# A change to a kernel

A Trainium2 kernel in Tile. Each change is traced through the code before it is run; then its result is given, and at the end why.

## The inputs

From the reference program:

~~~python
D_MODEL = 1024
BATCH = 1
SEQ = 256
DEPTH = 2
N_MEM = 256
HEAD_DIM = 64
MIX_WIDTH = D_MODEL
MEM_HEADS = 4
MEM_WIDTH = MEM_HEADS * HEAD_DIM
MAIN_WIDTH = MIX_WIDTH - MEM_WIDTH
SB_HEADS = MAIN_WIDTH // HEAD_DIM
CONV_WIDTH = 3
D_FF = -(-8 * D_MODEL // (3 * 256)) * 256
N_A_LAYERS = DEPTH // 2
N_B_LAYERS = DEPTH - N_A_LAYERS
BLOCK_Q = 128
EPS = 1e-6
CHUNK = 64
N_META = 16
Q_BLOCK = 128
N_MIXERS = 3
NEG_INF = -1e30
REL_BUCKETS = 32
REL_MAX_DIST = 128
REL_HEADS = 16
D_FF_2 = 2816
A_HEADS = 8
A_HD = 64
A_VD = 2 * A_HD
B_HEADS = 16
B_Q_RANK = 256
B_KV_RANK = 256
B_VD = 64
IDX_HEADS = 8
IDX_DIM = 64
TOPK_MAX = 256
C_Q_HEADS = 16
C_KV_HEADS = 2
C_GROUP = C_Q_HEADS // C_KV_HEADS
C_HD = 64
WINDOW = 128
WINDOW_CHUNKS = -(-WINDOW // CHUNK)
C_BEHIND = WINDOW_CHUNKS * CHUNK
_drawn_inputs = setup_inputs
def setup_inputs(seed=0):
    out = dict(first_inputs(seed))
    for name, value in second_inputs(seed + 1).items():
        if name != "x":
            out[name + "_2"] = value
    return out
def setup_inputs(seed=0):
    import zlib
    import numpy as np
    out = dict(_drawn_inputs(seed))
    spreads = {}
    factors = {'kv_norm': 2.742, 'mem_norm': 5.979, 'b_q_norm_2': 8.0}
    for name, (base, spread) in spreads.items():
        noise = np.random.default_rng([zlib.crc32(name.encode()), seed]).standard_normal(out[name].shape)
        drawn = base * np.exp(spread * noise) if base else spread * noise
        out[name] = __import__('jax').numpy.asarray(drawn.astype(out[name].dtype))
    for name, factor in factors.items():
        out[name] = (out[name] * factor).astype(out[name].dtype)
    return out
~~~

## The kernel

This version passes the check below. Parts that the changes do not touch are left out, as marked.

~~~python
from contextlib import ExitStack
import concourse.bass as bass
import concourse.tile as tile
from concourse import mybir
F32 = mybir.dt.float32
F32R = mybir.dt.float32r
AF = mybir.ActivationFunctionType
ALU = mybir.AluOpType
AX = mybir.AxisListType
PSUM = bass.MemoryType.PSUM
P = 128
S = 256
NM = 16
T = S + NM
D = 1024
KD = 8
# ... lines 17 to 19 left out
PAIRS = 6
EPS = 1e-6
LAM_INIT = 0.8 - 0.6 * 1.0
NBKT = 32
RELW = 2 * T - 1
ROW = RELW + 1
BIG = 1e30
HUGE = 3e38
TOPK = 64
PIECE = 1024
# ... lines 30 to 43 left out
def stream_plan():
    plan = []
    def put(name, n, cols, first=0, piece=PIECE):
        plan.extend((name, i, cols, piece) for i in range(first, first + n))
    def ffn(i):
        put(f"gu{i}", KF, 2048)
        put(f"wd{i}", 11, 2048)
    def wo(i):
        n = len(WO_FIRST[i])
        put(f"wo{i}", 4, 2 * n * P, piece=n * P)
        put(f"wo{i}b", 1, (KD - n) * D, piece=(KD - n) * P)
    put("a_in", 3, 2048)
    put("mkv0", 2, 2048)
    put("a_in", 7, 2048, 3)
    put("mkv1", 2, 2048)
    wo(0)
    ffn(0)
    for name, i in MIX1:
        put(name, 1, 2048, i)
    wo(1)
    ffn(1)
    ffn(2)
    put("aw", 12, 2048)
# ... lines 67 to 79 stand in the diff
class Net:
    def __init__(self, ctx, tc, a, out):
        self.ctx, self.tc, self.nc, self.a, self.out = ctx, tc, tc.nc, a, out
        self.uid = 0
        self.plan = stream_plan()
        self.pieces = [(i, x) for i, (_, _, c, n) in enumerate(self.plan) for x in range(0, c, n)]
        self.nraw, self.look = 3, 4
        self.pos = 0
        self.raws, self.parts = {}, {}
        self.dma_at = self.split_at = 0
    def pool(self, name, bufs=1, space=None, ctx=None, **kw):
        if space is not None:
            kw["space"] = space
        return (ctx or self.ctx).enter_context(self.tc.tile_pool(name=name, bufs=bufs, **kw))
    def nm(self, s):
        self.uid += 1
        return f"{s}_{self.uid}"
    def t(self, pool, shape, tag, dt=F32, bufs=None):
        return pool.tile(shape, dt, tag=tag, name=self.nm(tag), bufs=bufs)
    def banks(self, **tags):
        assert sum(tags.values()) <= 8
        self.psctx.close()
        self.ps = self.pool(self.nm("ps"), 1, PSUM, ctx=self.psctx, reuse_waits="tile")
        self.ps_tags = tags
    def bank(self, tag="mm"):
        return self.ps.tile([P, 512], F32, tag=tag, name=self.nm(tag), bufs=self.ps_tags[tag])
    def _dma(self, upto):
        while self.dma_at < min(upto, len(self.plan)):
            i = self.dma_at
            name, j, c, _ = self.plan[i]
# ... lines 110 to 129 left out
    def take(self, name, k):
        i = self.pos
        chunk = self.pieces[i][0]
        assert self.plan[chunk][0] == name, (self.plan[chunk], name)
        self._split(i + 1)
        self._dma(chunk + self.nraw)
        h, l, c = self.parts.pop(i)
        self.pos += 1
        return tuple(x[:, :c].rearrange("p (k m) -> p k m", k=k) for x in (h, l))
    def ahead(self):
        self._split(self.pos + self.look)
    def mm3(self, out, w, x, first, last, chk=False):
        mm = self.nc.tensor.matmul
        wh, wl = w
        xh, xl = x
        mm(out, wh, xh, start=first, stop=False, skip_group_check=chk)
        mm(out, wh, xl, start=False, stop=False, skip_group_check=chk)
        mm(out, wl, xh, start=False, stop=last, skip_group_check=chk)
    def split_act(self, h, l, src):
        self.nc.scalar.copy(h, src)
        self.nc.vector.tensor_tensor(l, src, h.bitcast(F32), ALU.subtract)
    def split_scaled(self, h, l, src, col):
        self.nc.scalar.activation(h, src, AF.Copy, scale=col)
        self.nc.vector.scalar_tensor_tensor(l, src, col, h.bitcast(F32), ALU.mult, ALU.subtract)
    def g(self, name, i=0, rows=P):
        o = GOFF[name] + i
        return self.gains[:rows, o : o + 1]
    def exp_ln(self):
        self.tc.keep_in_program_order(self.nc.scalar.preload_act_table_set("natural_log_exp_and_others"))
    def rsq(self, out, src, n, tmp=None, pool=False):
# ... lines 160 to 167 stand in the diff
        nc.scalar.activation(t, t, AF.Exp, scale=-0.5)
        if pool:
            tt = nc.gpsimd.tensor_tensor
            tt(u, u, t, ALU.mult)
            tt(u, u, t, ALU.mult)
            tt(u, u, t, ALU.mult)
            nc.vector.scalar_tensor_tensor(out, t, 1.5, u, ALU.mult, ALU.add)
        else:
            stt = nc.vector.scalar_tensor_tensor
            stt(u, src, n * EPS, t, ALU.add, ALU.mult)
            stt(u, u, -0.5 / n, t, ALU.mult, ALU.mult)
            stt(out, u, 1.5, t, ALU.add, ALU.mult)
    def sumsq(self, src, cols, eng=None):
        nc = self.nc
        n = len(src)
        acc = None
        for k in range(n):
            sq = self.t(self.p_ev, [P, T], "sq")
            nc.scalar.activation(sq[:, :cols], src[k], AF.Square)
            if acc is None:
                acc = sq
# ... lines 189 to 198 left out
    def y_tile(self, pool=None, cols=T):
        return tuple(self.t(pool or self.p_x, [P, KD, cols], "x" + c, F32R) for c in "hl")
# ... lines 201 to 205 left out
    def dense(self, name, x, cols, c0=0, first_phase=False, order=None, m_n=2, ps=("mm", "mm")):
        order = order or list(range(KD))
        xs = [(x[0][:, k, c0 : c0 + cols], x[1][:, k, c0 : c0 + cols]) for k in range(KD)]
        ws, banks = [], []
        cut = KD - 1 if first_phase else KD
        for m in range(m_n):
            ws.append(self.take(name, KD))
            banks.append(self.bank(ps[m]))
            self.over_k(banks[m][:, :cols], ws[m], xs, order, 0, cut)
        for m in range(m_n):
            self.over_k(banks[m][:, :cols], ws[m], xs, order, cut, KD)
        return banks
# ... lines 218 to 221 left out
    def token_major(self, name, x, rc, dst):
        ws = [self.take(name, 4) for _ in range(2)]
        for tt in range(2):
# ... lines 225 to 229 left out
            vh, vl = dst(tt)
            self.split_scaled(vh, vl, b[:, :S], rc[:, tt : tt + 1])
    def ffn(self, i, xp, r, cols, res, res_scale):
        nc = self.nc
        with ExitStack() as ctx:
# ... lines 235 to 247 left out
            for j in range(KF):
                banks = self.dense(f"gu{i}", xp, cols, first_phase=j == 0, ps=("mm", "z"))
# ... lines 250 to 271 left out
    def out_proj(self, i, y, cols, res):
        name, first = f"wo{i}", WO_FIRST[i]
        for order in (first, [k for k in range(KD) if k not in first]):
            n = len(order)
            for m in range(KD):
                w = self.take(name, n)
                bank = self.bank()
# ... lines 279 to 283 left out
    def run(self, upto=99):
# ... lines 285 to 288 left out
        self.banks(mm=3, z=3, o=2)
# ... lines 290 to 293 left out
        self.p_sm = self.pool("sm", 4)
# ... lines 295 to 303 left out
        self.ident = const.tile([P, P], F32, name="ident")
        self.ones = const.tile([P, P], F32, name="ones")
# ... lines 306 to 313 left out
        self.one = const.tile([P, 1], F32, name="one")
# ... lines 315 to 354 left out
    def row_scale(self, src, cols):
        ss = self.sumsq(src, cols)
# ... lines 357 to 359 left out
    def block_ffn(self, i, res, cols, gain, scale):
        xp = self.norm_in(res, cols, gain)
        r = self.row_scale(res, cols)
        self.ffn(i, xp, r, cols, res, scale)
    def mem_side(self, i, mx, r_row, r_col, pk, tag):
# ... lines 365 to 367 left out
        banks = self.dense(f"mkv{i}", mx, S)
# ... lines 369 to 373 left out
        vh = self.t(pk, [P, 2, S], tag + "vh", F32R)
        vl = self.t(pk, [P, 2, S], tag + "vl", F32R)
# ... lines 376 to 378 left out
    def pad_pairs(self, vh, vl, src, col, rows=P):
        s4 = src.rearrange("p (a e d) -> p a e d", e=2, d=64)
        for e in range(2):
            o = slice(192 * e, 192 * e + 64)
            if col is None:
                self.split_act(vh[:, :, o], vl[:, :, o], s4[:, :, e])
            else:
                self.split_scaled(vh[:, :, o], vl[:, :, o], s4[:, :, e], col)
    def cols_of(self, r_row, dst):
        b = self.bank("o")
        for tt in range(2):
            self.nc.tensor.transpose(b[:, tt * P : (tt + 1) * P], r_row[:, tt * P : (tt + 1) * P], self.ident)
        self.nc.vector.tensor_copy(dst, b[:, : 2 * P].rearrange("p (a b) -> p a b", a=2)[:, :, 0])
    def mem_pair(self, qm, mk, mv, p, y, pt, nb=2):
# ... lines 393 to 429 left out
    def pair_out(self, y, k, o):
        for e in range(2):
            r = slice(64 * e, 64 * e + 64)
            self.split_act(y[0][r, k, :S], y[1][r, k, :S], o[r, e * S : (e + 1) * S])
# ... lines 434 to 444 left out
    def block1_mix0(self, Xr):
# ... lines 446 to 448 left out
        with ExitStack() as ctx:
            pt = self.pool("mix0", 2, ctx=ctx)
            p1 = self.pool("mix0s", 1, ctx=ctx)
            xp = self.y_tile()
            ss = self.bank("o")
            for k in range(KD):
                self.split_scaled(xp[0][:, k, :S], xp[1][:, k, :S], Xr[k], self.g("mix0", k))
                sq = self.t(pt, [P, S], "sq0", bufs=4)
# ... lines 457 to 460 left out
            qh = self.t(p1, [P, 2, S], "qmh", F32R)
            ql = self.t(p1, [P, 2, S], "qml", F32R)
            banks = self.dense("a_in", xp, S)
# ... lines 464 to 485 left out
            for c in range(1, 10):
# ... lines 487 to 494 left out
                if c == 2:
# ... lines 496 to 500 left out
                    ss = self.sumsq(mems, S)
# ... lines 502 to 511 left out
    def block1_mix1(self, Xr):
        nc = self.nc
        with ExitStack() as ctx:
            pt = self.pool("mix1", 2, ctx=ctx)
            p1 = self.pool("mix1s", 1, ctx=ctx)
# ... lines 517 to 524 left out
            vh = self.t(p1, [P, 2, PAIRS, P], "vh", F32R)
            vl = self.t(p1, [P, 2, PAIRS, P], "vl", F32R)
# ... lines 527 to 531 left out
            def pair(p, q):
                avs = []
                for e in range(2):
                    rows = slice(e * 64, e * 64 + 64)
# ... lines 536 to 548 left out
                    mm = nc.tensor.matmul
# ... lines 550 to 575 left out
            def values(c):
                self.token_major("vsh", xk, rc, lambda tt: tuple(
                    v[:, tt, 2 * c : 2 * c + 2].rearrange("p a b -> p (a b)") for v in (vh, vl)))
                self.ahead()
# ... lines 580 to 606 left out
    def rel_table(self, pool):
# ... lines 608 to 612 left out
        nrb = self.t(pool, [NBKT, 16], "nrb", bufs=1)
        nc.vector.tensor_scalar(nrb, rb, -1.0, None, ALU.mult)
        t = self.rel_t
        for lo, hi in ((0, 512), (512, RELW)):
            b = self.bank("o")
            nc.tensor.matmul(b[:16, : hi - lo], nrb, oh[:, lo:hi], start=True, stop=True)
            nc.vector.tensor_copy(t[:, lo:hi], b[:16, : hi - lo])
        self.scr = self.tc.dram_tile([16, P, ROW], F32, name="scr")
        self.todo = list(range(16))
    def background(self):
        if self.todo:
            h = self.todo.pop(0)
            src = self.rel_t[h : h + 1, None, :].to_broadcast([1, P, RELW])
            self.nc.sync.dma_start(self.scr[h : h + 1, :, :RELW], src)
    def bias_tile(self, pool, h, meta):
        nc = self.nc
        b = self.t(pool, [P, 432], "nb")
        base = self.scr[h : h + 1, 0, 0:1]
        off = base.offset
        jobs = [(P, 127, T, 0), (P, 255, 144, T)] + ([(NM, T - 1, NM, 416)] if meta else [])
        for rows, c, n, at in jobs:
# ... lines 634 to 639 stand in the diff
        Xf = [X[:, k, :] for k in range(KD)]
        ss1 = self.sumsq(Xr, S)
        r1 = self.t(self.p_sm1(), [P, T], "r1")
        nc.vector.memset(r1[:, :NM], 1.0)
        self.rsq(r1[:, NM:], ss1[:, :S], D)
        for k in range(KD):
            nc.scalar.activation(Xr[k], Xr[k], AF.Copy, scale=self.g("fin", k))
        xp = self.norm_in(Xf, T, "l1_0")
        ss2 = self.sumsq(Xf, T)
        R = self.t(self.p_sm1(), [P, T], "R")
        nc.vector.tensor_tensor(R, ss2[:, :T], r1, ALU.mult)
        nc.vector.tensor_tensor(R, R, r1, ALU.mult)
        self.rsq(R, R, D)
        nc.vector.tensor_tensor(R, R, r1, ALU.mult)
        for k in range(KD):
            nc.gpsimd.tensor_tensor(Xr[k], Xr[k], r1[:, NM:], ALU.mult)
        self.ffn(2, xp, R, T, Xf, 0.5)
# ... lines 657 to 660 left out
    def diff_mix(self, X, Xf):
        nc, a = self.nc, self.a
        NH, LAG = 8, 2
        self.banks(mm=2, s=2, t=1, n=1, o=2)
        with ExitStack() as ctx:
            pt = self.pool("dif", 2, ctx=ctx)
            p1 = self.pool("difs", 1, ctx=ctx)
            pb = self.pool("difb", 2 * LAG + 2, ctx=ctx)
            xp = self.norm_in(Xf, T, "lm_0")
            R = self.row_scale(Xf, T)
# ... lines 671 to 690 left out
            def head_norm(x, gcol, tag):
                sq = self.t(pt, [P, T], tag + "sq", bufs=1)
                nc.scalar.activation(sq, x, AF.Square)
                ss = self.bank("n")
# ... lines 695 to 702 left out
            def prep(h):
                xs = []
                for bank in self.dense("aw", xp, T, first_phase=h == 0):
                    x = self.t(pt, [P, T], f"hx{len(xs)}")
                    nc.vector.tensor_tensor(x, bank[:, :T], R, ALU.mult)
                    xs.append(x)
                self.ahead()
                (v,) = self.dense("aw", xp, T, m_n=1)
                vx = self.t(pt, [P, T], "vx", bufs=1)
                nc.scalar.copy(vx, v[:, :T])
                self.ahead()
                nbs = []
                for m in range(2):
                    nb = self.bias_tile(pb, m * NH + h, True)
                    nc.gpsimd.memset(nb[:64, T - 64 : T], BIG)
                    nc.gpsimd.memset(nb[:64, 416 - 64 : 416], BIG)
                    nbs.append(nb)
                qs = head_norm(xs[0], gq, "q")
                ks = head_norm(xs[1], self.g("ak"), "k")
                b = self.bank("n")
                vs = tuple(self.t(pt, [P, 3, P], "v" + c, F32R, bufs=LAG + 1) for c in "hl")
                b3 = b[:, :384].rearrange("p (a b) -> p a b", a=3)
                for i, n in ((0, P), (1, P), (2, NM)):
                    nc.tensor.transpose(b3[:n, i], vx[:, i * P : i * P + n], self.ident)
                for i, n in ((0, P), (1, P), (2, NM)):
                    self.split_scaled(vs[0][:n, i], vs[1][:n, i], b3[:n, i], Rc[:n, i : i + 1])
                return qs, ks, vs, nbs
            def attend(h, qs, ks, vs, nbs):
                pm = []
                for m in range(2):
                    rows = slice(m * 64, m * 64 + 64)
# ... lines 734 to 737 left out
                    L = self.t(pt, [P, 432], f"L{m}")
                    st = self.t(self.p_sm, [P, 6], f"st{m}")
# ... lines 740 to 743 left out
                    for i, (qc, n, at, r) in enumerate(SEGS):
                        nc.scalar.activation(L[:r, at : at + n], L[:r, at : at + n], AF.Exp, scale=-1.0,
                                             bias=st[:r, i : i + 1], accum_out=st[:r, 3 + i : 4 + i])
                    nc.vector.reciprocal(st[:, 3:5], st[:, 3:5])
                    nc.vector.reciprocal(st[:NM, 5:6], st[:NM, 5:6])
                    if m:
                        nc.vector.tensor_scalar(st[:, 3:5], st[:, 3:5], nlam, None, ALU.mult)
                        nc.vector.tensor_scalar(st[:NM, 5:6], st[:NM, 5:6], nlam[:NM], None, ALU.mult)
                    else:
                        for i, (qc, n, at, r) in enumerate(SEGS):
                            c = slice(at, at + n)
                            nc.gpsimd.tensor_tensor(L[:r, c], L[:r, c], st[:r, 3 + i : 4 + i].to_broadcast([r, n]), ALU.mult)
                    pm.append((L, st))
                (L0, s0), (L1, s1) = pm
                for i, (qc, n, at, r) in enumerate(SEGS):
                    c = slice(at, at + n)
                    nc.vector.scalar_tensor_tensor(L0[:r, c], L1[:r, c], s1[:r, 3 + i : 4 + i], L0[:r, c], ALU.mult, ALU.add)
                b1, b2 = self.bank("t"), self.bank("o")
                pT = self.probs_t(L0, pt, b1, b2[:, T:], True)
                o = b2
                self.apply_v(o, NM, pT, lambda i, n: (vs[0][:n, i], vs[1][:n, i]), True, True, meta=True)
                sq = self.t(pt, [P, T], "osq", bufs=1)
                nc.scalar.activation(sq, o[:, :T], AF.Square)
                ss = b1
                nc.tensor.matmul(ss[:, :T], self.ones, sq, start=True, stop=True)
                self.rsq(sq, ss[:, :T], P, tmp=(pt, "o"))
                nc.vector.scalar_tensor_tensor(sq, o[:, :T], gs, sq, ALU.mult, ALU.mult)
# ... lines 771 to 779 stand in the diff
        nc = self.nc
        tr = nc.tensor.transpose
        tr(b1[:, :P], L[:, T : T + P], self.ident)
        tr(b1[:, P : 2 * P], L[:, :P], self.ident)
        tr(b1[:, 2 * P : 3 * P], L[:, P : 2 * P], self.ident)
        tr(b1[:NM, 3 * P : 4 * P], L[:, 2 * P : T], self.ident)
        tr(b2[:NM, :P], L[:, T + P : T + P + NM], self.ident)
        w2 = P
        if meta:
            tr(b2[:NM, P : P + NM], L[:NM, 416:432], self.ident[:NM, :NM])
            w2 += NM
        h1 = self.t(pt, [P, 4 * P], "pTh", F32R)
        l1 = self.t(pt, [P, 4 * P], "pTl", F32R)
        h2 = self.t(pt, [NM, P + NM], "pRh", F32R)
        l2 = self.t(pt, [NM, P + NM], "pRl", F32R)
        self.split_act(h1[:, : 3 * P], l1[:, : 3 * P], b1[:, : 3 * P])
        self.split_act(h1[:NM, 3 * P :], l1[:NM, 3 * P :], b1[:NM, 3 * P :])
        self.split_act(h2[:, :w2], l2[:, :w2], b2[:NM, :w2])
        return (h1, l1), (h2, l2)
    def apply_v(self, o, c0, pT, v, first, last, meta=False):
        (h1, l1), (h2, l2) = pT
        a, b = slice(c0, c0 + P), slice(c0 + P, c0 + 2 * P)
        m = self.mm3
        m(o[:, c0 : c0 + S], v(0, P), (h1[:, :S], l1[:, :S]), first, False, chk=True)
        m(o[:, b], v(1, P), (h1[:, S : S + P], l1[:, S : S + P]), False, False, chk=True)
        m(o[:, b], v(2, NM), (h1[:NM, S + P :], l1[:NM, S + P :]), False, False, chk=True)
        m(o[:, a], v(1, NM), (h2[:, :P], l2[:, :P]), False, last and not meta, chk=True)
        if meta:
# ... lines 808 to 864 stand in the diff
                self.mm3(bw[:8, :S], (w[0][:, k], w[1][:, k]), (xp[0][:, k, NM:], xp[1][:, k, NM:]), k == 0, k == KD - 1)
# ... lines 866 to 876 stand in the diff
                b = self.bank()
                for k in range(2):
                    c = slice(m * P, (m + 1) * P)
# ... lines 880 to 896 stand in the diff
                    else:
# ... lines 898 to 995 stand in the diff
    half, exact = NBKT // 2, NBKT // 4
    rel = np.arange(-(T - 1), T)
    n = np.abs(rel)
    ratio = np.log(np.maximum(n, 1).astype(np.float32) / np.float32(exact)).astype(np.float32)
    large = exact + (ratio / np.float32(math.log(128 / exact)) * np.float32(half - exact)).astype(np.int32)
    large = np.minimum(large, half - 1)
    return np.where(rel > 0, half, 0) + np.where(n < exact, n, large)
def layout(inputs):
    import numpy as np
    x = {k: np.asarray(v) for k, v in inputs.items()}
    f32 = np.float32
    out = {}
    def fm(a):
        t, d = a.shape
        return np.ascontiguousarray(a.T.reshape(d // P, P, t).transpose(1, 0, 2))
# ... lines 1011 to 1013 left out
    def pieces(name, ps, per):
        out[name] = np.stack([np.concatenate(ps[i : i + per], axis=1) for i in range(0, len(ps), per)])
    def chunks(name, w, order=None, width=P, per=2):
        n = w.shape[1] // width
        order = range(n) if order is None else order
        pieces(name, [chunk(w[:, j * width : (j + 1) * width], width) for j in order], per)
    def wo(i, w):
        first = WO_FIRST[i]
        for name, ks, per in ((f"wo{i}", first, 2), (f"wo{i}b", [k for k in range(KD) if k not in first], KD)):
            rows = np.concatenate([w[k * P : (k + 1) * P] for k in ks])
# ... lines 1024 to 1036 left out
    chunks("a_in", a_in, order)
# ... lines 1038 to 1043 left out
        ffn(2 + 2 * i, x["ffn1_wi_2"][i][:, :FF], x["ffn1_wi_2"][i][:, FF:], x["ffn1_wo_2"][i])
        ffn(3 + 2 * i, x["ffn2_wi_2"][i][:, :FF], x["ffn2_wi_2"][i][:, FF:], x["ffn2_wo_2"][i])
        wo(2 + i, x["w_out_2"][i])
    kv = x["w_kv_shared"]
    chunks("ksh", kv[:, :768])
    chunks("vsh", kv[:, 768:], width=2 * P, per=1)
    chunks("b_in", x["b_in"][0])
    order = []
    for h in range(8):
        order += [h, 8 + h, 16 + h]
# ... lines 1054 to 1066 stand in the diff
    qk = x["a_qk_norm_2"][0]
    cols = {
        "mem": col(x["mem_norm"]), "mix0": col(x["mix_norm"][0]), "mix1": col(x["mix_norm"][1]),
        "kv": col(x["kv_norm"]), "ffn0": col(x["ffn_norm"][0]), "ffn1": col(x["ffn_norm"][1]),
        "fin": col(x["final_norm"]),
        "l1_0": col(x["ln_ffn1_2"][0]), "l1_1": col(x["ln_ffn1_2"][1]),
        "lm_0": col(x["ln_mix_2"][0]), "lm_1": col(x["ln_mix_2"][1]),
        "l2_0": col(x["ln_ffn2_2"][0]), "l2_1": col(x["ln_ffn2_2"][1]),
        "conv": np.concatenate([col(x["conv_w"][0][j]) for j in range(3)], axis=1),
        "aq": np.concatenate([qk[0], qk[0]])[:, None], "ak": np.concatenate([qk[1], qk[1]])[:, None],
        "sub": col(x["a_subln_2"][0]),
        "cq": col(x["b_latent_norm_2"][0][0]), "ckv": col(x["b_latent_norm_2"][0][1]),
        "bq": col(x["b_q_norm_2"][0]),
    }
    out["gains"] = np.concatenate([cols[n] for n, _ in GAINS], axis=1)
# ... lines 1082 to 1084 left out
    out["cident"] = np.eye(P, dtype=f32)
    blk = np.zeros((P, P), f32)
    blk[:64, :64] = blk[64:, 64:] = 1
    out["cblk"] = blk
    out["ctri"] = np.where(np.arange(P)[:, None] >= np.arange(P)[None, :], -1, 0).astype(f32)
    oh = np.zeros((NBKT, RELW), f32)
    oh[_rel_buckets(), np.arange(RELW)] = 1
    out["coh"] = oh
    return {k: np.ascontiguousarray(v) for k, v in out.items()}
def build(nc, tc, aps, out, upto=99):
    with ExitStack() as ctx:
        Net(ctx, tc, aps, out).run(upto)
def kernel(**inputs):
    import numpy as _np
    import concourse.bacc as _bacc
    import concourse.tile as _tile
    from concourse import mybir as _mybir
    from concourse.bass_utils import run_bass_kernel_spmd as _run
    lay = layout(inputs)
    nc = _bacc.Bacc("TRN2", target_bir_lowering=False, num_devices=1)
    arrays, aps = {}, {}
    for name, arr in lay.items():
# ... lines 1107 to 1113 stand in the diff
    return _np.ascontiguousarray(got.transpose(2, 1, 0).reshape(1, S, D))
~~~

## The check

Each version is built for the chip and then run in the instruction-level simulator with its race detector on. The run must end, and the outputs must be finite and agree with the reference within bounds. A version can fail by a data race, a semaphore race, a deadlock, NaN or inf, wrong values, a read of memory that it has not written, or a refusal by the build. The simulator fills memory that was never written with NaN and refuses most reads of bytes that still belong to an earlier tile. Tile gives a tile its slot at its first write; tiles of one tag take their slots in the order in which the code first writes them, while other ready work may be reordered; a deadlock over slots is found when the kernel is built.

## Change 1, to the kernel above

~~~diff
--- before.py
+++ after.py
@@ -67,13 +67,17 @@
     wo(2)
     ffn(3)
     ffn(4)
-    put("bw", 2, 2048)
-    put("bw2", 1, 1024)
+    put("bw", 1, 2048)
+    put("bwi", 1, 1024)
     put("bwx", 1, 64)
     put("uqi", 1, 1024)
-    for i in range(4):
+    put("bw2", 1, 2048)
+    put("uq", 1, 1024)
+    put("uv", 1, 512)
+    put("uq", 1, 1024, 1)
+    for i in range(1, 4):
         put("uv", 1, 512, i)
-        put("uq", 1, 2048, i)
+        put("uq", 2, 1024, 2 * i)
     wo(3)
     ffn(5)
     return plan
@@ -160,8 +164,9 @@
         nc = self.nc
         rows, cols = out.shape
         p, tag = tmp or (self.p_ev, "")
-        t = self.t(p, [P, T], tag + "nr", bufs=1)[:rows, :cols]
-        u = self.t(p, [P, T], tag + "nr2", bufs=1)[:rows, :cols]
+        w = cols if tmp else T
+        t = self.t(p, [P, w], tag + "nr", bufs=1)[:rows, :cols]
+        u = self.t(p, [P, w], tag + "nr2", bufs=1)[:rows, :cols]
         nc.scalar.activation(t, src, AF.Ln, scale=1.0 / n, bias=self.eps[:rows])
         if pool:
             nc.scalar.activation(u, src, AF.Identity, scale=-0.5 / n, bias=self.neps[:rows])
@@ -634,6 +639,13 @@
             src = bass.AP(base.tensor, off + c, [[ROW - 1, rows], [1, n]])
             nc.sync.dma_start(b[:rows, at : at + n], src)
         return b
+    def dsa_bias(self, pool, h, W, bufs):
+        b = self.t(pool, [P, W], "nb", bufs=bufs)
+        base = self.scr[h : h + 1, 0, 0:1]
+        for at, c, n in ((0, T - 1, P), (P, T - 1 - NM, NM), (W - T, T - 1 - NM - P, T)):
+            src = bass.AP(base.tensor, base.offset + c, [[ROW - 1, P], [1, n]])
+            self.nc.sync.dma_start(b[:, at : at + n], src)
+        return b
     def boundary_ffn(self, X):
         nc = self.nc
         Xr = [X[:, k, NM:] for k in range(KD)]
@@ -771,9 +783,9 @@
                 self.split_act(y[0][:, h], y[1][:, h], sq)
             st = [prep(h) for h in range(LAG)]
             for h in range(NH):
-                attend(h, *st[h])
                 if h + LAG < NH:
                     st.append(prep(h + LAG))
+                attend(h, *st[h])
             self.out_proj(2, y, T, Xf)
         self.banks(mm=3, z=3, o=2)
     def probs_t(self, L, pt, b1, b2, meta):
@@ -808,57 +820,53 @@
             m(o[:, :NM], v(0, NM), (h2[:, P:], l2[:, P:]), False, last, chk=True)
     def dsa_mix(self, X, Xr, Xf):
         nc, a = self.nc, self.a
+        NH, LAG = 16, 3
+        self.banks(mm=2, s=2, b=1, n=1, o=2)
         with ExitStack() as ctx:
             p1 = self.pool("dsas", 1, ctx=ctx)
             stage = ctx.enter_context(ExitStack())
-            pa = self.pool("dsaa", 1, ctx=stage)
+            pa = self.pool("dsaa", 1, ctx=stage, reuse_waits="tile")
             xp = self.norm_in(Xf, T, "lm_1")
             R = self.row_scale(Xf, T)
             gk = p1.tile([P, 2], F32, name="gk")
             nc.vector.tensor_tensor(gk, self.gains[:, GOFF["ckv"] : GOFF["ckv"] + 2],
                                     self.gains[:, GOFF["bq"] : GOFF["bq"] + 2], ALU.mult)
-            nc.vector.tensor_scalar(gk, gk, -0.0625, None, ALU.mult)
-            def latent(banks, c0, cols):
+            nc.vector.tensor_scalar(gk, gk, -16.0, None, ALU.mult)
+            def latent(banks, c0, cols, pool):
                 xs = []
                 for b in banks:
-                    x = self.t(pa, [P, T], self.nm("lat"))[:, :cols]
+                    x = self.t(pool, [P, T], self.nm("lat"))[:, :cols]
                     nc.vector.tensor_tensor(x, b[:, :cols], R[:, c0:], ALU.mult)
                     xs.append(x)
                 ss = self.sumsq(xs, cols)
-                r = self.t(pa, [P, T], self.nm("latr"))[:, :cols]
+                r = self.t(pool, [P, T], self.nm("latr"))[:, :cols]
                 self.rsq(r, ss[:, :cols], 256)
                 return xs, r
-            def two(name):
-                return (self.t(p1, [P, 2, T], name + "h", F32R), self.t(p1, [P, 2, T], name + "l", F32R))
-            def scaled(dst, k, x, g, r, cols):
+            def two(name, cols):
+                return tuple(self.t(p1, [P, 2, cols], name + c, F32R) for c in "hl")
+            def scaled(dst, k, c0, x, g, r, cols):
                 t = self.t(self.p_ev, [P, T], "ea")[:, :cols]
                 nc.vector.scalar_tensor_tensor(t, x, g, r, ALU.mult, ALU.mult)
-                self.split_act(dst[0][:, k, :cols], dst[1][:, k, :cols], t)
-            cq, ckv, ckg = two("cq"), two("ckv"), two("ckg")
+                self.split_act(dst[0][:, k, c0 : c0 + cols], dst[1][:, k, c0 : c0 + cols], t)
+            cq, ckv, ckg = two("cq", S), two("ckv", 32 + T), two("ckg", P + T)
             bq = self.dense("bw", xp, S, c0=NM, first_phase=True)
             self.ahead()
-            xs, r = latent(bq, NM, S)
+            xs, r = latent(bq, NM, S, pa)
             for k in range(2):
-                scaled(cq, k, xs[k], self.g("cq", k), r, S)
-            bi = self.dense("bw", xp, T)
+                scaled(cq, k, 0, xs[k], self.g("cq", k), r, S)
+            (bi,) = self.dense("bwi", xp, T, m_n=1)
             self.ahead()
             ki = self.t(pa, [P, T], "ki")
-            nc.vector.tensor_tensor(ki, bi[0][:, :T], R, ALU.mult)
+            nc.vector.tensor_tensor(ki, bi[:, :T], R, ALU.mult)
             kq = self.t(pa, [P, T], "kq")
             nc.scalar.activation(kq, ki, AF.Square)
-            ssk = self.bank("o")
+            ssk = self.bank("n")
             nc.tensor.matmul(ssk[:, :T], self.blk, kq, start=True, stop=True)
             self.rsq(kq, ssk[:, :T], 64)
             kih = self.t(pa, [P, T], "kih", F32R)
             kil = self.t(pa, [P, T], "kil", F32R)
             nc.vector.scalar_tensor_tensor(ki, ki, 0.125, kq, ALU.mult, ALU.mult)
             self.split_act(kih, kil, ki)
-            bk = self.dense("bw2", xp, T, m_n=1)
-            self.ahead()
-            xs, r = latent([bi[1], bk[0]], 0, T)
-            for k in range(2):
-                scaled(ckv, k, xs[k], self.g("ckv", k), r, T)
-                scaled(ckg, k, xs[k], gk[:, k : k + 1], r, T)
             w = self.take("bwx", KD)
             bw = self.bank()
             for k in range(KD):
@@ -866,11 +874,6 @@
             self.ahead()
             wi = p1.tile([8, S], F32, name="wi")
             nc.vector.scalar_tensor_tensor(wi, bw[:8, :S], 8.0 ** -0.5, R[:8, NM:], ALU.mult, ALU.mult)
-            bt = self.bank("o")
-            for tt in range(2):
-                nc.tensor.transpose(bt[:, tt * 8 : tt * 8 + 8], wi[:, tt * P : (tt + 1) * P], self.ident[:8, :8])
-            wc = p1.tile([P, 2, 8], F32, name="wc")
-            nc.vector.tensor_copy(wc, bt[:, :16].rearrange("p (a b) -> p a b", a=2))
             qi = (self.t(pa, [P, 4, S], "qih", F32R), self.t(pa, [P, 4, S], "qil", F32R))
             w = self.take("uqi", 2)
             for m in range(4):
@@ -880,17 +883,24 @@
                     self.mm3(b[:, :S], (w[0][:, k, c], w[1][:, k, c]), (cq[0][:, k, :S], cq[1][:, k, :S]), k == 0, k == 1)
                 self.split_act(qi[0][:, m], qi[1][:, m], b[:, :S])
             self.ahead()
-            segs = [(slice(P, S), T, 0, 1), (slice(0, P), NM + P, T, 0)]
-            sc = self.t(pa, [P, 416], "sc")
+            bt = self.bank("n")
+            for tt in range(2):
+                nc.tensor.transpose(bt[:, tt * 8 : tt * 8 + 8], wi[:, tt * P : (tt + 1) * P], self.ident[:8, :8])
+            wc = p1.tile([P, 2, 8], F32, name="wc")
+            nc.vector.tensor_copy(wc, bt[:, :16].rearrange("p (a b) -> p a b", a=2))
+            isegs = [(slice(P, S), T, 0, 1), (slice(0, P), NM + P, T, 0)]
+            W = NM + P + NM + T
+            segs = [(slice(0, P), 0, NM + P, slice(0, NM + P), 0), (slice(P, S), P, T, slice(NM + P + NM, W), 1)]
+            sc = self.t(p1, [P, 416], "sc")
             for h in range(8):
                 rows = slice((h % 2) * 64, (h % 2) * 64 + 64)
-                s = self.bank("o")
-                for qc, n, at, tt in segs:
+                s = self.bank("s")
+                for qc, n, at, tt in isegs:
                     self.mm3(s[:, at : at + n], (qi[0][rows, h // 2, qc], qi[1][rows, h // 2, qc]),
                              (kih[rows, :n], kil[rows, :n]), True, True)
-                rl = self.t(pa, [P, 416], f"rl{h % 2}")
+                rl = self.t(pa, [P, 416], "rl", bufs=2)
                 nc.scalar.activation(rl, s[:, :416], AF.Relu)
-                for qc, n, at, tt in segs:
+                for qc, n, at, tt in isegs:
                     c = slice(at, at + n)
                     if h == 0:
                         nc.vector.tensor_scalar(sc[:, c], rl[:, c], wc[:, tt, h : h + 1], None, ALU.mult)
@@ -898,98 +908,150 @@
                         nc.vector.scalar_tensor_tensor(sc[:, c], rl[:, c], wc[:, tt, h : h + 1], sc[:, c], ALU.mult, ALU.add)
             nc.vector.memset(sc[:64, T - 64 : T], -BIG)
             nc.vector.memset(sc[:64, 416 - 64 : 416], -BIG)
-            wk = self.t(pa, [P, 416], "wk")
-            src = sc
-            for it in range(TOPK // 8):
-                for qc, n, at, tt in segs:
-                    c = slice(at, at + n)
-                    m8 = self.t(self.p_sm, [P, 8], f"m8{tt}")
-                    nc.vector.max(m8, src[:, c])
-                    nc.vector.match_replace(wk[:, c], m8, src[:, c], -HUGE)
-                src = wk
-            msk = self.t(p1, [P, 416], "msk")
-            nc.vector.tensor_tensor(msk, wk, sc, ALU.is_equal)
-            nc.vector.tensor_scalar(msk, msk, BIG, None, ALU.mult)
+            wk = self.t(p1, [P, 416], "wk")
+            msk = self.t(p1, [P, W], "msk")
+            nc.gpsimd.memset(msk[:, NM + P : NM + P + NM], 0.0)
+            def top_rounds(lo, hi):
+                for it in range(lo, hi):
+                    src = wk if it else sc
+                    for qc, n, at, tt in isegs:
+                        c = slice(at, at + n)
+                        m8 = self.t(self.p_sm, [P, 8], f"m8{tt}")
+                        nc.vector.max(m8, src[:, c])
+                        nc.vector.match_replace(wk[:, c], m8, src[:, c], -HUGE)
+            vs = [tuple(self.t(p1, [P, 4, S], f"v{i}{c}", F32R) for c in "hl") for i in range(2)]
+            for v in vs[0] + vs[1]:
+                nc.gpsimd.memset(v[:48, 2:].bitcast(F32), 0.0)
+            def values(g):
+                w = self.take("uv", 2)
+                for i, (c0, n) in enumerate(((32 + NM, P), (32 + NM + P, P), (0, 48))):
+                    b = self.bank()
+                    for k in range(2):
+                        c = slice(c0, c0 + n)
+                        self.mm3(b[:n, :S], (ckv[0][:, k, c], ckv[1][:, k, c]), (w[0][:, k], w[1][:, k]), k == 0, k == 1)
+                    vh, vl = vs[g % 2]
+                    if i < 2:
+                        self.split_act(vh[:, i], vl[:, i], b[:, :S])
+                    else:
+                        for j, r in ((2, slice(0, NM)), (3, slice(32, 32 + NM))):
+                            self.split_act(vh[r, j], vl[r, j], b[r, :S])
+                self.ahead()
+            y = self.y_tile()
+            wqs, hs = {}, {}
+            def prep(h):
+                if h % 2 == 0:
+                    wqs[0] = self.take("uq", 2)
+                wq = wqs[0]
+                b = self.bank()
+                b3 = b.rearrange("p (a b) -> p a b", a=2)
+                for m in range(2):
+                    c = slice((h % 2) * S + m * P, (h % 2) * S + (m + 1) * P)
+                    for k in range(2):
+                        self.mm3(b3[:, m], (wq[0][:, k, c], wq[1][:, k, c]), (cq[0][:, k], cq[1][:, k]), k == 0, k == 1)
+                if h % 2 == 1:
+                    self.ahead()
+                nb = self.dsa_bias(pt, h, W, LAG + 2)
+                sq = self.t(pt, [P, 2, S], "qsq")
+                nc.scalar.activation(sq, b3, AF.Square)
+                qh = self.t(pt, [P, 2, S], "qh", F32R, bufs=LAG + 1)
+                ql = self.t(pt, [P, 2, S], "ql", F32R, bufs=LAG + 1)
+                self.split_act(qh, ql, b3)
+                ss = self.bank("n")
+                for tt in range(2):
+                    for k in range(2):
+                        nc.tensor.matmul(ss[:, tt : tt + 1], sq[:, k, tt * P : (tt + 1) * P], self.ones[:, :1],
+                                         start=k == 0, stop=k == 1)
+                st = self.t(pt, [P, 8], "qst", bufs=LAG + 2)
+                self.rsq(st[:, 0:2], ss[:, :2], 256, tmp=(pt, "q"))
+                nc.vector.scalar_tensor_tensor(st[:, 2:4], ss[:, :2], 256 * EPS, st[:, 0:2], ALU.add, ALU.mult)
+                nc.vector.tensor_scalar(st[:, 0:2], st[:, 0:2], -1.0 / 256, None, ALU.mult)
+                hs[h] = (qh, ql), nb, st
+            def mask(h):
+                _, nb, st = hs[h]
+                for qc, k0, n, c, tt in segs:
+                    nc.gpsimd.tensor_tensor(nb[:, c], nb[:, c], st[:, 2 + tt : 3 + tt].to_broadcast([P, n]), ALU.mult)
+                    nc.gpsimd.tensor_tensor(nb[:, c], nb[:, c], msk[:, c], ALU.add)
+            os = {}
+            def attend(h):
+                q, nb, st = hs.pop(h)
+                e = h % 2
+                s = self.bank("s")
+                L = Ls[e]
+                for qc, k0, n, c, tt in segs:
+                    for k in range(2):
+                        self.mm3(s[:, c], (q[0][:, k, qc], q[1][:, k, qc]),
+                                 (ckg[0][:, k, k0 : k0 + n], ckg[1][:, k, k0 : k0 + n]), k == 0, k == 1)
+                for qc, k0, n, c, tt in segs:
+                    nc.vector.tensor_tensor_reduce(L[:, c], s[:, c], nb[:, c], 1.0, HUGE, ALU.add, ALU.min, st[:, 4 + tt : 5 + tt])
+                nc.vector.scalar_tensor_tensor(st[:, 4:6], st[:, 4:6], -1.0, st[:, 0:2], ALU.mult, ALU.mult)
+                for qc, k0, n, c, tt in segs:
+                    nc.scalar.activation(L[:, c], L[:, c], AF.Exp, scale=st[:, tt : tt + 1],
+                                         bias=st[:, 4 + tt : 5 + tt], accum_out=st[:, 6 + tt : 7 + tt])
+                nc.vector.reciprocal(st[:, 6:8], st[:, 6:8])
+                for qc, k0, n, c, tt in segs:
+                    nc.vector.tensor_scalar(L[:, c], L[:, c], st[:, 6 + tt : 7 + tt], None, ALU.mult)
+                b = self.bank("b")
+                M = slice(3 * P, 4 * P)
+                tr = nc.tensor.transpose
+                tr(b[:, :P], L[:, :P], self.ident)
+                tr(b[:, P : 2 * P], L[:, W - S : W - P], self.ident)
+                tr(b[:, 2 * P : 3 * P], L[:, W - P :], self.ident)
+                tr(b[:48, M], L[:, P : P + 48], self.ident)
+                ph = self.t(pt, [P, 4 * P], "ph", F32R)
+                pl = self.t(pt, [P, 4 * P], "pl", F32R)
+                self.split_act(ph[:, : 3 * P], pl[:, : 3 * P], b[:, : 3 * P])
+                self.split_act(ph[:48, M], pl[:48, M], b[:48, M])
+                if not e:
+                    os[0] = self.bank("o")
+                o = os[0]
+                vh, vl = vs[h // 4 % 2]
+                vc = slice(h // 2 % 2 * P, h // 2 % 2 * P + P)
+                q0, q1 = slice(e * S, e * S + P), slice(e * S + P, e * S + 2 * P)
+                for oc, rows, i, pc in ((slice(e * S, e * S + S), slice(0, P), 0, slice(0, S)),
+                                        (q1, slice(0, P), 1, slice(S, S + P)),
+                                        (q0, slice(0, 48), 2, M), (q1, slice(0, 48), 3, M)):
+                    self.mm3(o[:, oc], (vh[rows, i, vc], vl[rows, i, vc]), (ph[rows, pc], pl[rows, pc]),
+                             e == 0 and i == 0, e == 1 and i == 3, chk=True)
+                if e:
+                    self.pair_out(y, h // 2, o)
             stage.close()
             pt = self.pool("dsa", 2, ctx=ctx, reuse_waits="tile")
-            pb = self.pool("dsab", 3, ctx=ctx, reuse_waits="tile")
-            VN = 3
-            vs = []
+            Ls = [self.t(pt, [P, W], f"L{e}", bufs=1) for e in range(2)]
+            for L in Ls:
+                nc.gpsimd.memset(L[:, P + NM : P + 2 * NM], 0.0)
+            top_rounds(0, 2)
+            bk = self.dense("bw2", xp, T)
+            self.ahead()
+            xs, r = latent(bk, 0, T, p1)
+            for k in range(2):
+                scaled(ckg, k, P, xs[k], gk[:, k : k + 1], r, T)
+                scaled(ckv, k, 32, xs[k], self.g("ckv", k), r, T)
             for i in range(2):
-                vs.append([self.t(pt, [P, VN, 2, 2 * P], f"v{c}", F32R) for c in "hl"])
-                for v in vs[i]:
-                    nc.gpsimd.memset(v.bitcast(F32), 0.0)
-            def values(g):
-                w = self.take("uv", 2)
-                for i, n in ((0, P), (1, P), (2, NM)):
-                    b = self.bank()
-                    for k in range(2):
-                        c = slice(i * P, i * P + n)
-                        self.mm3(b[:n, :S], (ckv[0][:, k, c], ckv[1][:, k, c]), (w[0][:, k], w[1][:, k]), k == 0, k == 1)
-                    vh, vl = vs[g % 2]
-                    self.pad_pairs(vh[:n, i], vl[:n, i], b[:n, :S], None)
-                self.ahead()
-            y = self.y_tile()
-            def prep(h, wq, cc):
-                qx = self.t(pt, [P, 2, S], "qx")
-                st = self.t(self.p_sm, [P, 2], "qst")
-                for tt in range(2):
-                    b = self.bank()
-                    for k in range(2):
-                        c = slice(tt * P, (tt + 1) * P)
-                        self.mm3(b[:, :S], (cq[0][:, k, c], cq[1][:, k, c]), (wq[0][:, k, cc], wq[1][:, k, cc]), k == 0, k == 1)
-                    nc.scalar.activation(qx[:, tt], b[:, :S], AF.Square, accum_out=st[:, tt : tt + 1])
-                    self.rsq(st[:, tt : tt + 1], st[:, tt : tt + 1], 256)
-                    nc.vector.tensor_scalar(qx[:, tt], b[:, :S], st[:, tt : tt + 1], None, ALU.mult)
-                b = self.bank("o")
-                b3 = b.rearrange("p (a b) -> p a b", a=2)
-                for k in range(2):
-                    for tt in range(2):
-                        nc.tensor.transpose(b3[:, k, tt * P : (tt + 1) * P], qx[:, tt, k * P : (k + 1) * P], self.ident)
-                q = (self.t(pt, [P, 2, S], "qh", F32R), self.t(pt, [P, 2, S], "ql", F32R))
-                self.split_act(q[0], q[1], b3)
-                nb = self.bias_tile(pb, h, False)
-                nc.gpsimd.tensor_tensor(nb[:, :416], nb[:, :416], msk, ALU.add)
-                return q, nb
-            def attend(h, q, nb, o):
-                s = self.bank("o")
-                for qc, n, at, tt in segs:
-                    for k in range(2):
-                        self.mm3(s[:, at : at + n], (q[0][:, k, qc], q[1][:, k, qc]),
-                                 (ckg[0][:, k, :n], ckg[1][:, k, :n]), k == 0, k == 1)
-                L = self.t(pt, [P, 416], "L")
-                st = self.t(self.p_sm, [P, 4], "dst")
-                for i, (qc, n, at, tt) in enumerate(segs):
-                    c = slice(at, at + n)
-                    nc.vector.tensor_tensor_reduce(L[:, c], s[:, c], nb[:, c], 1.0, HUGE, ALU.add, ALU.min, st[:, i : i + 1])
-                    nc.scalar.activation(L[:, c], L[:, c], AF.Exp, scale=-1.0, bias=st[:, i : i + 1], accum_out=st[:, 2 + i : 3 + i])
-                nc.vector.reciprocal(st[:, 2:4], st[:, 2:4])
-                for i, (qc, n, at, tt) in enumerate(segs):
-                    c = slice(at, at + n)
-                    nc.vector.tensor_scalar(L[:, c], L[:, c], st[:, 2 + i : 3 + i], None, ALU.mult)
-                pT = self.probs_t(L, pt, self.bank("o"), self.bank("o"), False)
-                e = h % 2
-                vh, vl = vs[h // 4 % 2]
-                vv = lambda i, n: tuple(v[:n, i, h // 2 % 2, e * P : (e + 1) * P] for v in (vh, vl))
-                self.apply_v(o, 0, pT, vv, e == 0, e == 1)
-                if e:
-                    self.split_act(y[0][:, h // 2, :S], y[1][:, h // 2, :S], o[:, :S])
-            st = {}
-            o = None
-            for h in range(16):
-                if h % 4 == 0:
-                    values(h // 4)
-                if h % 2 == 0:
-                    wq = self.take("uq", 2)
-                st[h] = prep(h, wq, slice((h % 2) * S, (h % 2 + 1) * S))
-                if h % 2 == 1:
-                    self.ahead()
-                if h:
-                    if h % 2 == 1:
-                        o = self.bank("o")
-                    attend(h - 1, *st.pop(h - 1), o)
-            attend(15, *st.pop(15), o)
+                nc.gpsimd.tensor_copy(ckg[i][:, :, :P], ckg[i][:, :, P + NM : P + NM + P])
+                nc.gpsimd.tensor_copy(ckv[i][:, :, :32], ckv[i][:, :, 32:64])
+            top_rounds(2, 3)
+            prep(0)
+            top_rounds(3, 5)
+            prep(1)
+            top_rounds(5, 7)
+            values(0)
+            top_rounds(7, 8)
+            for to, fr, n in ((0, T + NM, P), (P, T, NM), (W - T, 0, T)):
+                nc.vector.tensor_tensor(msk[:, to : to + n], wk[:, fr : fr + n], sc[:, fr : fr + n], ALU.is_equal)
+            nc.vector.tensor_scalar(msk, msk, BIG, None, ALU.mult)
+            for h in range(2):
+                mask(h)
+            prep(2)
+            mask(2)
+            for h in range(NH):
+                if h % 4 == 1 and h // 4 < 3:
+                    values(h // 4 + 1)
+                if h + LAG < NH:
+                    prep(h + LAG)
+                    mask(h + LAG)
+                attend(h)
             self.out_proj(3, y, S, Xr)
+        self.banks(mm=3, z=3, o=2)
 def _rel_buckets():
     import math
     import numpy as np
@@ -1054,13 +1116,13 @@
     chunks("aw", x["a_w_in_2"][0], order)
     bw = x["b_w_in_2"][0]
     cq, ckv, ki, wx = bw[:, :256], bw[:, 256:512], bw[:, 512:576], bw[:, 576:584]
-    bw = np.concatenate([cq, ki, ki, ckv], axis=1)
-    chunks("bw", bw[:, : 4 * P])
-    chunks("bw2", bw[:, 4 * P :], per=1)
+    chunks("bw", cq)
+    chunks("bwi", np.concatenate([ki, ki], axis=1), per=1)
+    chunks("bw2", ckv)
     out["bwx"] = chunk(np.ascontiguousarray(wx), 8)[None]
     uq = x["b_w_uq_2"][0]
     chunks("uqi", uq[:, 4096:], width=512, per=1)
-    chunks("uq", uq[:, :4096], width=512)
+    chunks("uq", uq[:, :4096], width=512, per=1)
     chunks("uv", x["b_w_uv_2"][0].transpose(1, 0, 2).reshape(256, D), width=256, per=1)
     def col(v):
         return v.reshape(-1, P).T
@@ -1107,7 +1169,7 @@
         arrays[f"in_{name}_dram"] = arr
         aps[name] = nc.dram_tensor(f"in_{name}_dram", arr.shape, _mybir.dt.from_np(arr.dtype), kind="ExternalInput").ap()
     out = nc.dram_tensor("out_0_dram", (P, KD, S), F32, kind="ExternalOutput").ap()
-    with _tile.TileContext(nc) as tc:
+    with _tile.TileContext(nc, schedule_with_timeline_sim=True) as tc:
         build(nc, tc, aps, out)
     r = _run(nc, [arrays], core_ids=[0])
     got = r.results[0]["out_0_dram"]
~~~

### Trace

1. Hunks in order.
- stream_plan: bw, bwi, bwx, uqi, bw2, uq0, uv0, uq1, then (uv i, uq 2i, uq 2i+1) for i=1..3.
- rsq: scratch width `cols` when `tmp` is given.
- dsa_bias: new [P, W] tile "nb", three DMAs from scr.
- diff_mix: prep(h+LAG) is now traced before attend(h); touches tags qs/ks, "vh"/"vl", "nb" and the banks.
- dsa_mix: banks mm2 s2 b1 n1 o2; ckv has 32+T columns, ckg has P+T; new isegs/segs, W=432; sc, wk, msk, vs in p1; new prep, mask, attend; top-k rounds interleaved.
- layout: bw, bwi, bw2 and uq change; bwi and uq have per=1.
- TileContext gains `schedule_with_timeline_sim=True`.

2. Stream order. `put` defaults to piece=1024. bw has 2 pieces and dense takes 2. bwi has 1, bwx 1, uqi 1, bw2 2. uq0 is taken by prep(0) (h even), prep(1) takes nothing, values(0) takes uv0, prep(2) takes uq1. In the loop h=0 gives prep(3), no take. At h=1, values(1) takes uv1 and prep(4) takes uq2. At h=3 prep(6) takes uq3. At h=5 it is uv2 then uq4, at h=7 uq5, at h=9 uv3 then uq6, at h=11 uq7. The plan matches, so the assert in `take` holds. Layout uq is 4096/512 = 8 chunks of 2×512 = 1024 columns, which agrees.

3. diff_mix reorder, slot counts. When prep(h+2) is traced before attend(h), heads h, h+1 and h+2 are live. `vs` has `bufs=LAG + 1` = 3, which is enough. `pb` has `2 * LAG + 2` = 6 slots for 2 tiles per head × 3 heads = 6, also enough. The qs/ks tiles come from head_norm lines 695–702, which are left out. The printed counts are exactly three heads' worth. Bank "n" (1 slot) is written and read within prep; of prep and attend, "o" and "t" are used only within attend. rsq's "onr" scratch has cols = T as before. The printed lines show no slot cycle.

4. Does values(g+1) overwrite live values? At h=1, values(1) writes vs[1] while heads 0–3 read vs[0]. At h=5, values(2) writes vs[0], last read by attend(3), which is traced earlier. At h=9, values(3) writes vs[1], last read by attend(7). These are same-tile write-after-read hazards, and Tile orders them.

5. dsa slots. qh/ql have 4 slots: at trip h, prep(h+3) is written while h, h+1 and h+2 are pending, so 4 are live. nb and qst have 5 slots for 4 live. wq for heads 0 and 1 is consumed by prep(1) before the uv take. Banks total 2+2+1+1+2 = 8. `bk` holds both "mm" slots and latent reads them at once. The bank tag in sumsq sits on left-out lines; diff_mix calls row_scale under banks with no "z", and dsa_mix lacks only "t" of that set.

6. Unwritten reads: ckv. `scaled(ckv, k, 32, …, T)` writes columns 32..304. The copy `ckv[i][:, :, :32] ← 32:64` fills 0..32. values reads (48,128), (176,128) and (0,48), and all are written. Rows of the third product are 0–15 meta, 16–31 tokens 0–15, 32–47 meta. Only rows 0–15 go to slot 2 and rows 32–47 to slot 3. `memset(v[:48, 2:]…, 0.0)` zeroes the remaining rows of slots 2 and 3 before they are read as `rows = slice(0, 48)`.

7. ckg. Columns 128..400 hold meta and then tokens. The copy puts columns 144..272 (tokens 0–127) into 0..128. Segment 0 (k0=0, n=144) is tokens 0–127 then meta. Segment 1 (k0=128, n=272) is meta then tokens 0–255. It lands in s[:, 160:432], inside 512 columns.

8. L and the transposes. L[:, 144:160] is zeroed once by `memset(L[:, P + NM : P + 2 * NM], 0.0)` and no segment writes it. `L[:, 128:176]` is q0-meta, zeros, q1-meta, which matches rows 0–15 and 32–47 of step 6. W−S = 176..304 is tokens 0–127 for q1, and 304..432 is tokens 128–255. ph[:, :256] is then keys 0–127 × queries 0–255, the operand for i=0. Slot 1 serves q1 only. Rows 48 and up of ph[:, M] are never read.

9. nb and msk. The DMAs write 0..128, 128..144 and 160..432; mask and the reduce touch only segment columns, so the hole is never read. msk's hole is written by the memset before `tensor_scalar(msk, msk, BIG…)` reads the full width. The sc layout for q0 at offset T is meta then tokens: (0 ← T+16, 128), (128 ← T, 16) and (160 ← 0, 272) are consistent with step 7.

10. Bias offsets. The old code used c=127 for q1 with keys from position 0, and the new code has T−1−NM−P = 127. The old q0 offset was 255, and the new one is 255 for meta keys and 271 = 255+16 for tokens. The largest index is 271+127 = 398 < 543; the smallest is 127−127 = 0.

11. Arithmetic. With ss = Σq², rsq gives r = (ss/256+eps)^−½. st[2:4] = (ss+256eps)·r = 256/r. s = −16·qk, where qk is the product with the unnormalised q. L = −16qk + nb·256/r. Scale is −r/256, so scale·L = r·qk/16 − nb. The old exponent was 0.0625·r·qk − nb, which is identical. bias = −min·scale, so the exponent scale·(L−min) ≤ 0. A masked entry has 1e30·r/256 in the exponent and gives 0. The non-causal sc entries at −BIG are never among the top 64 for rows 0–63, which have 80 and 208 valid keys, so is_equal marks them as masked. No overflow arises.

12. PSUM accumulation. The Trainium skill, "PSUM — Partial Sum Buffer", states that a start clears the written-bits of the whole bank, not the data, and that a later matmul overwrites where the bit is clear. In prep, group m=0 ends before m=1 starts, and ss groups tt=0 and tt=1 are likewise sequential. In o, only e=0, i=0 starts. For e=1, i=0 the first write into 256..512 finds bits clear and overwrites, and later writes add. pair_out takes rows 64e.. of columns e·S.., the head's own value columns within vc.

13. Legality. The gpsimd ops touch SBUF only. Float32r memsets use bitcast, while `nc.gpsimd.tensor_copy` moves float32r to float32r directly; whether GpSimd takes that dtype, the Trainium skill does not say. Partition starts are 0, 32 and 64. `activation` with pointer scale and bias is described in "ScalarE: Activation LUTs". top_rounds covers iterations 0..7 once each, in order.

14. SBUF. p1 now holds cq 4096, ckv 4864, ckg 6400, sc and wk 3328, msk 1728, vs 16384 and latents 3264 bytes. The old vs took 2×2×6144 = 24576 bytes. New pt tiles: qh/ql 16384, nb 8640, ph/pl 8192, qsq 4096, L 3456. The total cannot be formed because the base pools are left out.

15. Weighing. No printed line yields a certain fault. The riskiest new access is the 48-column transpose over L's gap together with vs slots 2 and 3, closed by the two memsets in steps 6 and 8. The remaining risks are a slot deadlock from qs/ks in the reordered diff_mix, SBUF space, and the float32r GpSimd copy, and none is shown by the printed lines. The forecast is a pass.

Verdict before the run: it passes the check (chance of passing: 57 in 100).

### Result

The version passed the check.

## Why change 1 passed

A near version failed with a data race:

~~~text
PsumBankConflict: PSUM bank conflict (core 0): PE WRITE(o_2652_17689) and the earlier PE WRITE(o_2652_17689) both use PSUM bank 1, partitions 0-31, and nothing orders them: the earlier instruction is PE instruction #11339 and engine PE is only synchronized with PE instructions through #11322. PSUM collision: two Tensor Engine matmuls from different row tiles (stationary operands at SBUF partitions 0 and 32, tiling mode 32x128) write the same PSUM bank quadrant (partitions 0-127 and 0-127) without ordering. The PE array runs different row tiles of one tiling mode concurrently; on trn2 this is NRT error 1004 (PSUM_COLLISION) at 4 or more fp32 columns per matmul and silently wrong sums at 1-2 c [cut]
~~~

From that version to this one:

~~~diff
--- before.py
+++ after.py
@@ -920,5 +920,7 @@
                         nc.vector.max(m8, src[:, c])
                         nc.vector.match_replace(wk[:, c], m8, src[:, c], -HUGE)
-            vs = [tuple(self.t(p1, [P, 3, S], f"v{i}{c}", F32R) for c in "hl") for i in range(2)]
+            vs = [tuple(self.t(p1, [P, 4, S], f"v{i}{c}", F32R) for c in "hl") for i in range(2)]
+            for v in vs[0] + vs[1]:
+                nc.gpsimd.memset(v[:48, 2:].bitcast(F32), 0.0)
             def values(g):
                 w = self.take("uv", 2)
@@ -929,5 +931,9 @@
                         self.mm3(b[:n, :S], (ckv[0][:, k, c], ckv[1][:, k, c]), (w[0][:, k], w[1][:, k]), k == 0, k == 1)
                     vh, vl = vs[g % 2]
-                    self.split_act(vh[:n, i], vl[:n, i], b[:n, :S])
+                    if i < 2:
+                        self.split_act(vh[:, i], vl[:, i], b[:, :S])
+                    else:
+                        for j, r in ((2, slice(0, NM)), (3, slice(32, 32 + NM))):
+                            self.split_act(vh[r, j], vl[r, j], b[r, :S])
                 self.ahead()
             y = self.y_tile()
@@ -1004,7 +1010,7 @@
                 for oc, rows, i, pc in ((slice(e * S, e * S + S), slice(0, P), 0, slice(0, S)),
                                         (q1, slice(0, P), 1, slice(S, S + P)),
-                                        (q0, slice(0, NM), 2, M), (q1, slice(32, 32 + NM), 2, M)):
+                                        (q0, slice(0, 48), 2, M), (q1, slice(0, 48), 3, M)):
                     self.mm3(o[:, oc], (vh[rows, i, vc], vl[rows, i, vc]), (ph[rows, pc], pl[rows, pc]),
-                             e == 0 and i == 0, e == 1 and rows.start == 32, chk=True)
+                             e == 0 and i == 0, e == 1 and i == 3, chk=True)
                 if e:
                     self.pair_out(y, h // 2, o)
~~~

The exposed place is the pair of meta-key products in `attend` that both write bank `o`. In the near version they ran with `slice(0, NM)` and `slice(32, 32 + NM)` on one slot of `vh`/`vl`. The message names two PE writes to `o_2652_17689` with stationary operands at partitions 0 and 32 in tiling mode 32x128, which matches those slices. The deciding rule comes from the message and from the Trainium skill, "PSUM — Partial Sum Buffer": different row tiles run at the same time and must not write one bank without ordering. Disjoint columns `q0` and `q1` do not help, since the rule goes by bank and quadrant.

The passing version uses `(q0, slice(0, 48), 2, M), (q1, slice(0, 48), 3, M)`. All four products into `o` now start at partition 0, so no second row tile writes the bank. The wider contraction stays exact because `memset(v[:48, 2:].bitcast(F32), 0.0)` zeroes slots 2 and 3, and `values` fills only rows 0–15 of slot 2 and rows 32–47 of slot 3. The other query block's probabilities in `ph[:48, M]` therefore meet zeros. The old `apply_v` was safe for the same reason: every `v(i, n)` slice started at partition 0. The chip was not run.

The trace in hindsight. Steps 6 and 8 decided it: the zeroed slots and the gap in `L` make the 48-row products exact. No step asked why both products start at partition 0; step 12 checked written-bits only and never tested row tiles against bank `o`. Step 10 holds: the first DMA reaches 271+127 = 398 and the third 127+271 = 398, both at partition 0, and the third falls to 127−127 = 0 at partition 127. Steps 3, 5 and 14 rested on left-out lines. The pass settles qs/ks slots, SBUF space and the build's acceptance of the float32r GpSimd copy.

To carry over. When a change adds matmuls with a short contraction into one PSUM bank, compare the start partitions of their stationary operands. Different starts within one tiling mode mean different row tiles; where they write the same bank and quadrant they need explicit ordering or a change such as separate banks or a common start, here reached with zero padding.
